# A change to a kernel

A Trainium2 kernel in raw Bass. Each change is traced through the code before it is run; then its result is given, and at the end why.

## The inputs

From the reference program:

~~~python
D_MODEL = 1024
BATCH = 1
SEQ = 256
DEPTH = 2
D_MIX = D_MODEL
N_GROUPS = 4
GROUP_WIDTH = D_MIX // N_GROUPS
HEAD_DIM = 64
N_HEADS_GROUP = GROUP_WIDTH // HEAD_DIM
CONF_KERNEL = 31
SHORT_KERNEL = 3
FFN_KERNEL = 3
D_FF = 2816
BLOCK_Q = 128
RET_CHUNK = 128
ROPE_BASE = 10000.0
NORM_EPS = 1e-6
N_IN_SLICES = 12
D_IN = N_IN_SLICES * GROUP_WIDTH
DEPTH_2 = 1
GRID_W = 64
CTX_LEN = 256
NH_M = 4
DQK_M = D_MODEL // 8
DV_M = D_MODEL // 4
MLSTM_CHUNK = 128
NH_D = 8
DH_D = D_MODEL // 16
Q_BLOCK = 128
N_EXPERTS = 32
TOP_K = 4
D_FF_2 = D_MODEL
SWIGLU_LIMIT = 7.0
SWIGLU_ALPHA = 1.702
EXPERT_BLOCK = 128
SPLIT_SIZES = (NH_M * DQK_M, NH_M * DQK_M, NH_M * DV_M, 4 * NH_M, NH_M * DV_M,
               NH_D * 2 * DH_D, NH_D * 2 * DH_D, NH_D * 2 * DH_D, D_MODEL, D_MODEL)
IN_COLS = sum(SPLIT_SIZES)
_drawn_inputs = setup_inputs
def setup_inputs(seed=0):
    out = dict(first_inputs(seed))
    for name, value in second_inputs(seed + 1).items():
        if name != "x":
            out[name + "_2"] = value
    return out
def setup_inputs(seed=0):
    import zlib
    import numpy as np
    out = dict(_drawn_inputs(seed))
    spreads = {}
    factors = {'conf_ln_b': 4.476,
     'ctx_2': 2.887,
     'ada_b_2': 4.112,
     'norm1_g_2': 8.0,
     'norm2_g_2': 6.953,
     'mlstm_gate_b_2': 2.72,
     'mlstm_norm_g_2': 8.0,
     'diff_lambda_2': 8.0,
     'diff_norm_g_2': 8.0,
     'router_b_2': 8.0,
     'exp_b1_2': 28.921,
     'exp_b2_2': 64.0,
     'final_norm_g_2': 8.979}
    for name, (base, spread) in spreads.items():
        noise = np.random.default_rng([zlib.crc32(name.encode()), seed]).standard_normal(out[name].shape)
        drawn = base * np.exp(spread * noise) if base else spread * noise
        out[name] = jnp.asarray(drawn.astype(out[name].dtype))
    for name, factor in factors.items():
        out[name] = (out[name] * factor).astype(out[name].dtype)
    return out
~~~

## The kernel

This version passes the check below. Parts that the changes do not touch are left out, as marked.

~~~python
from contextlib import ExitStack
import numpy as np
import concourse.bass as bass
from concourse import mybir
F32 = mybir.dt.float32
F32R = mybir.dt.float32r
ALU = mybir.AluOpType
ACT = mybir.ActivationFunctionType
AX = mybir.AxisListType.X
P = 128
T = 256
TT = T // P
D = 1024
KC = D // P
DEPTH = 2
GW = 256
HD = 64
NH = GW // HD
# ... lines 19 to 26 left out
XHAT_AT = 2526
CAT_AT = XHAT_AT + 2 * 2048
HALF = 2048
# ... lines 30 to 33 left out
UNIT = 1024
# ... lines 35 to 53 left out
def shape_constants():
    c = np.zeros((P, N_CONST), np.float32)
    def put(name, a):
        at, n = CONSTS[name]
        c[:, at:at + n] = np.asarray(a, np.float32).reshape(P, n)
    i = np.arange(P)
    put("ident", np.eye(P))
    put("ones", np.ones((P, P)))
    put("suffix", i[:, None] >= i[None, :])
    strict = (i[:, None] < i[None, :]).astype(np.float32)
    mask = np.concatenate([strict, np.ones((P, P)), strict], axis=1)
    put("sb_mask", mask)
    put("sb_neg", np.where(mask > 0, 0.0, -1e30))
    log_gamma = np.log1p(-np.exp2(-5.0 - np.arange(NH)))
# ... lines 68 to 72 left out
        decay.append(np.concatenate([diag, full, diag], axis=1) * SCALE)
    put("ret_decay", np.stack(decay, axis=1))
    inv = (np.float32(10000.0) ** (-np.arange(0, HD, 2, dtype=np.float32) / np.float32(HD))).astype(np.float32)
    pos = (i[:, None] + P * np.arange(TT)[None, :]).astype(np.float32)
    ang = (pos[:, :, None] * inv[None, None, :]).astype(np.float32)
    cos, sin = np.cos(ang), np.sin(ang)
    put("ret_cos", np.tile(np.concatenate([cos, cos], -1)[:, :, None, :], (1, 1, NH, 1)))
    put("ret_sin", np.tile(np.concatenate([-sin, sin], -1)[:, :, None, :], (1, 1, NH, 1)))
# ... lines 81 to 84 left out
LAYER_SLOTS += [("down", 5)]
assert 2 * len(LAYER_SLOTS) % RING == 0
LAYER_ROUNDS = 2 * len(LAYER_SLOTS) // RING
# ... lines 88 to 94 stand in the diff
    kind, g = LAYER_SLOTS[slot]
    if kind == "down":
        return ("D", 3) if n == len(UNITS) - 1 else None
    return ({"in": "s", "up": "U"}[kind], 2 * g + j // 2) if j % 2 else None
PASSES = [(0, 0), (0, 1), (1, 0)]
# ... lines 100 to 114 left out
ST = 2 * TT
S = ST * P
NHD, DHD = 8, 64
N_EXP, TOP_K = 32, 4
CAP = 64
PAIRS = N_EXP // 2
W_IN2_COLS = dict(mq=0, mk=512, mv=1024, gates=2048, mo=2064, dq=3088, dk=4112, dv=5136, pa=6160, pb=7184)
LAM_INIT = 0.2
LIMIT, ALPHA = 7.0, 1.702
# ... lines 124 to 130 stand in the diff
def shape_constants2():
    c = np.zeros((P, N_CONST2), np.float32)
    def put(name, a):
        at, n = CONSTS2[name]
        c[:, at:at + n] = np.asarray(a, np.float32).reshape(P, n)
    i = np.arange(P)
    d = i % DHD
    nf = DHD // 4
    inv = (np.float32(10000.0) ** (-np.arange(nf, dtype=np.float32) / np.float32(nf))).astype(np.float32)
    tok = np.arange(T)
# ... lines 141 to 143 left out
    put("rope_cos", np.cos(ang))
    put("rope_sin", np.where(first[:, None], -np.sin(ang), np.sin(ang)))
    partner = np.where(first, i + nf, i - nf)
    put("partner", partner[:, None] == i[None, :])
# ... lines 148 to 154 stand in the diff
B2_SLOTS += [("mv", 0), ("ada", 8), ("ada", 9), ("mv", 1), ("ada", 10), ("ada", 11), ("mo", 0), ("mo", 1)]
B2_SLOTS += [(k, g) for g in (0, 1) for k in ("dv", "dq", "dk")]
# ... lines 157 to 161 left out
for _n, (_kind, _s) in enumerate(B2_SLOTS):
# ... lines 163 to 178 left out
            ITEM_UNIT[_kind, _tiles * _s + _i] = ITEM_UNIT[_kind, _tiles * (_s + 1) - 1]
B2_BANKS = []
# ... lines 181 to 187 stand in the diff
B2_BANKS += [("ada", 10, 2), ("ada", 11, 0)] + [("mo", i, 4 + i) for i in range(4)]
B2_BANKS += [("mR", 10, 1), ("mR", 11, 2), ("MR", 0, 3)]
# ... lines 190 to 197 left out
B2_BANKS += _heads_banks()
for _g in (0, 1):
    B2_BANKS += [("dv", 4 * _g + i, i) for i in range(4)]
    if _g == 0:
        B2_BANKS += [("AT", i, 4 + i) for i in range(4)]
    B2_BANKS += [("dq", 4 * _g, 4), ("dk", 4 * _g, 5), ("rot", 4 * _g, 4)]
    for _h in range(4 * _g, 4 * _g + 4):
        B2_BANKS += [("S", 4 * _h + i, i) for i in range(4)]
        B2_BANKS += [("dq", _h + 1, 4), ("dk", _h + 1, 5)] if _h % 4 < 3 else []
        B2_BANKS += [("PT", 2 * _h, 7), ("PT", 2 * _h + 1, 6)]
        B2_BANKS += [("rot", _h + 1, 4)] if _h % 4 < 3 else []
        B2_BANKS += [("O", _h, 5)]
for _g in (0, 1):
    B2_BANKS += [("pa", 2 * _g, 4), ("pa", 2 * _g + 1, 5), ("pb", 2 * _g, 6), ("pb", 2 * _g + 1, 7)]
    B2_BANKS += [("BT", i, i) for i in range(4)] if _g == 0 else []
    B2_BANKS += [("wa", 2 * _g, 0), ("wa", 2 * _g + 1, 1), ("wb", 2 * _g, 2), ("wb", 2 * _g + 1, 3)]
B2_BANKS += [("Y", i, 4 + i) for i in range(4)]
B2_BANKS += [("R", i, i) for i in range(4)]
B2_BANKS += [("L", 0, 4), ("PC", 0, 5), ("CN", 0, 6), ("gT", 0, 7)]
B2_BANKS += [("YM", i, i) for i in range(4)]
MOE_BANKS = [("G", 0, 4), ("G", 1, 5), ("GLU", 0, 6), ("LIN", 0, 7), ("GLU", 1, 4), ("LIN", 1, 5),
             ("ST", 0, 6), ("AT2", 0, 7), ("OUT", 0, 4), ("OUT", 1, 5), ("AT2", 1, 6)]
PAIR_SLOTS = [("w1", x, q) for q in range(4) for x in (0, 1)] + [("w2", x, q) for q in range(2) for x in (0, 1)]
PLACE_OF_HALF = {s: i for i, s in enumerate((5, 6, 7, 8, 9, 10, 11, 3, 4, 0, 1, 2))}
PAIR_RING = 6
PACKED_KINDS = [slot for slot in B2_SLOTS if slot[0] not in ("ada", "wa", "wb", "wo")]
# ... lines 224 to 230 left out
B2_WHERE, B2_FILLS = bank_rounds(B2_BANKS)
# ... lines 232 to 241 left out
def build_program(nc, w, out):
    with ExitStack() as ctx:
        def sb(name, n, p=P):
            return ctx.enter_context(nc.sbuf_tensor(name, [p, n], F32))
# ... lines 246 to 256 stand in the diff
        work = sb("work", WORK)
        offset = [0]
# ... lines 259 to 312 left out
        def extra(n, *shape):
            at = extra_at[0]
            extra_at[0] += n
            assert extra_at[0] <= CAT_AT + 1024 + 4096
            return shaped(work[:, at:at + n], shape)
# ... lines 318 to 322 left out
        def at(start, n, *shape):
            assert start + n <= WORK
            return shaped(work[:, start:start + n], shape)
# ... lines 326 to 333 stand in the diff
            a, n = CONSTS2[name]
            return const2[:, a:a + n]
        flatten = lambda v: v.rearrange("p a b -> p (a b)")
        low, mid = 0, XHAT_AT + TT * D
# ... lines 338 to 344 stand in the diff
        m_v = at(high, ST * NHM * 258, ST, NHM, 258)
        m_kT = at(high + 4128, NHM * S, NHM, S)
# ... lines 347 to 350 left out
        decay = [at(low, 2 * ST * T, 2, ST * T), at(XHAT_AT, 2 * ST * T, 2, ST * T)]
# ... lines 352 to 354 left out
        d_kT = at(high, 4 * S, 4, S)
        d_v = at(high + 2048, ST * 512, ST, 512)
# ... lines 357 to 360 left out
        probs = at(low, 2048, 2, 2, S)
        b_row = xhat
        squares = at(low, 2 * D)
        b_outT = at(high, KC * T, KC, T)
        gate_a, gate_bb = at(low, 1024), at(low + 1024, 1024)
# ... lines 366 to 372 left out
        pick = at(mid + 1024, TT * P, TT, P)
# ... lines 374 to 377 left out
        actT = at(low, KC * P, KC, P)
        pick_e = at(low + 1024, P)
        gT = at(low + 1152, T)
# ... lines 381 to 394 left out
        passes = ctx.enter_context(nc.sbuf_tensor("passes", [P, 1], mybir.dt.int32))
        small = sb("small", 944)
# ... lines 397 to 405 left out
        gates = tiny(64, ST, 16)
        f_neg, f_abs, f_min, log_f = (tiny(32, ST * 2, 4) for _ in range(4))
        g_sub = tiny(32, ST, 8)
# ... lines 409 to 419 left out
        filled = [sem(f"bank{b}_filled") for b in range(8)]
        evacuated = [sem(f"bank{b}_evacuated") for b in range(8)]
        half_loaded = [sem(f"half_slot{s}_loaded") for s in range(RING)]
        expert_loaded = [sem(f"expert_slot{s}_loaded") for s in range(PAIR_RING)]
        hT_high_ready, w_high_ready, w_split, unit_used, product_ready, ff_high_ready, c_loaded = (
            sem(n) for n in ("hT_high_ready", "weights_high_ready", "weights_split", "unit_used", "ff_product_ready",
                             "ff_high_ready", "c_loaded"))
        slot_free = sem("slot_free")
        const_loaded, x_loaded, mix_par_loaded, ffn_par_loaded = (
            sem(n) for n in ("const_loaded", "x_loaded", "mix_par_loaded", "ffn_par_loaded"))
        zeros_ready, tables_loaded = sem("zeros_ready"), sem("tables_loaded")
        x_ready = sem("x_ready")
        act_step, dve_step = sem("act_step"), sem("dve_step")
        rms_ready, xhat_tile_ready, xhat_ready = (sem(n) for n in ("rms_ready", "xhat_tile_ready", "xhat_ready"))
        x_tile_ready, head_rms_ready = sem("x_tile_ready"), sem("head_rms_ready")
        sb_abs, sb_log, sb_soft, sb_arg, sb_attn = (
            sem(n) for n in ("sb_abs_ready", "sb_log_ready", "sb_soft_ready", "sb_arg_ready", "sb_attn_ready"))
        rq_ready, rk_ready, ret_var_ready, ret_std_ready, ret_ready = (
            sem(n) for n in ("rq_ready", "rk_ready", "ret_var_ready", "ret_std_ready", "ret_ready"))
        conf_ready, conf_sq_ready, conf_normed, conf_cat = (
            sem(n) for n in ("conf_conv_ready", "conf_sq_ready", "conf_normed", "conf_cat_ready"))
        sc_cat = sem("sc_cat_ready")
        tap_ready, silu_ready, ff_ready = (sem(n) for n in ("first_tap_ready", "silu_ready", "ff_ready"))
        out_stored = sem("out_stored")
        names = ("early_loaded ctx_loaded g_bias_loaded norm_row_loaded late_loaded siluc_ready scale1_ready ctx_hat_ready "
# ... lines 445 to 447 left out
        (early_loaded, ctx_loaded, g_bias_loaded, norm_row_loaded, late_loaded, siluc_ready, scale1_ready, ctx_hat_ready,
         gate_abs_ready, gate_log_ready, gate_ready, cummax_ready, m_neg_ready, decay_exp_ready,
         h_ready, h_normed, lam_sum_ready, lam_exp_ready, qk_ready, row_max_ready, probs_ready,
         attn_ready, b_normed, y_ready) = (sem(n) for n in names)
        pairs_step, mask_ready, exp_ready, gates_ready, passes_ready = (
            sem(n) for n in ("pairs_step", "chosen_ready", "exp_ready", "expert_gates_ready", "passes_ready"))
        b1_zeroed, picks_ready, sig_ready, hidden_ready, combined, out_ready = (
            sem(n) for n in ("b1_rows_zeroed", "picks_ready", "glu_sigmoid_ready", "hidden_ready", "pair_combined",
# ... lines 456 to 463 stand in the diff
            b, n = earlier_fills(key, l)
            pe.wait_ge(evacuated[b], n + 1)
            return psum[:, b, :]
        def take(eng, key, l):
            b, n = earlier_fills(key, l)
            eng.wait_ge(filled[b], n + 1)
            return psum[:, b, :]
        def after_evacuation(eng, key, l):
# ... lines 472 to 478 stand in the diff
            return half_place(h % RING)
        def slot_ready(pe, n, l, n_k):
# ... lines 481 to 488 left out
        def unit_weights(n, v):
            slot, j = UNITS[n]
            kind, g = LAYER_SLOTS[slot]
# ... lines 492 to 498 stand in the diff
            raw = half_place(h % RING)
            if n_k == KC:
                return raw.rearrange("p (k n) -> p k n", k=KC)[:, :, (j % 2) * P:(j % 2 + 1) * P], h
            at = j % (n_units // 2) * UNIT
            return raw[:, at:at + UNIT].rearrange("p (k n) -> p k n", k=n_k), h
# ... lines 504 to 510 left out
            slot, j = B2_UNITS[n]
            return 2 * slot + j // 2
        def unit_weights2(n, v):
# ... lines 514 to 520 stand in the diff
                return raw.rearrange("p (k n) -> p k n", k=KC)[:, :, (j % 2) * P:(j % 2 + 1) * P]
            return raw.rearrange("p (k n) -> p k n", k=4)[:, 2 * (j % 2):2 * (j % 2) + 2, :]
        def units_ahead(split, units):
# ... lines 524 to 529 left out
        def next_units(h):
            return ITEM_UNIT["dk", h + 1] if h % 4 < 3 else ITEM_UNIT["dk", h] + UNIT_BUFFERS
# ... lines 532 to 534 left out
        def slot_used(eng, l, n):
            kind, s = B2_SLOTS[n] if l == L2 else LAYER_SLOTS[n]
            last_item = {"ada": s, "wa": 2 * s + 1, "wb": 2 * s + 1}
# ... lines 538 to 555 left out
        def last_unit(kind, g):
            return max(n for n, (slot, _) in enumerate(UNITS) if LAYER_SLOTS[slot] == (kind, g))
        def ffn_stages(split, convolve, finish):
            n, pending, whole = MIX_UNITS, None, None
            for slot in range(8, len(LAYER_SLOTS)):
# ... lines 561 to 569 left out
                        if i == 3:
                            pending, whole = None, pending
                if kind == "up":
# ... lines 573 to 579 stand in the diff
            rows = expert_place(n).rearrange("p (k n) -> p k n", k=n_k)
            return lambda k, c0, c1: rows[:, k, c0:c1]
        def over_pairs(eng, pair):
# ... lines 583 to 601 left out
        def _(sp):
            def load_slot(l, n):
# ... lines 604 to 606 left out
                elif kind == "down":
                    pairs_ = w["ffn_down"][l]
                    two = [pairs_[2 * s + h] if s < 5 else pairs_[10, :, h * UNIT:(h + 1) * UNIT] for h in (0, 1)]
# ... lines 610 to 613 left out
                elif kind in ("ada", "wa", "wb"):
                    two = [w[{"ada": "ada_w_2", "wa": "w_branch_a_2", "wb": "w_branch_b_2"}[kind]][s, h] for h in (0, 1)]
# ... lines 616 to 637 left out
            def pair(it, j):
                for n, (kind, xx, q) in enumerate(PAIR_SLOTS):
# ... lines 640 to 642 left out
                    sp.dma_start(expert_place(n), src).then_inc(expert_loaded[n % PAIR_RING], 16)
# ... lines 644 to 649 left out
        def _(pool):
# ... lines 651 to 654 left out
            for dst, src in ((flatten(gate_w), w["gate_w_2"]),
# ... lines 656 to 659 left out
                pool.dma_start(dst, src).then_inc(early_loaded, 16)
# ... lines 661 to 677 left out
        def _(act):
# ... lines 679 to 696 left out
            def evac(key, l, out_, in_, func=ACT.Copy, **kw):
                nc.scalar.activation(out_, in_, func, **kw).then_inc(evacuated[bank_of(key)], 1)
# ... lines 699 to 710 left out
            def layer(l):
                n_step[0] = 0
                def split(n):
# ... lines 714 to 717 left out
                    nc.scalar.activation(unit_weights(n, 0), raw, ACT.Copy).then_inc(w_high_ready, 1)
# ... lines 719 to 747 left out
                evac(("s", 10), l, flat(sc_c), take(act, ("s", 10), l))
                act.wait_ge(sb_arg, l + 1)
                nc.scalar.activation(z, z, ACT.Exp).then_inc(sb_attn, 1)
                for c in (0, 1):
                    evac(("SB", c), l, catT[:, 2 + c, :], take(act, ("SB", c), l)[:, 0:T])
                after_evacuation(act, ("CM", 0), l)
                nc.scalar.activation(conf_sq, conf, ACT.Square).then_inc(conf_sq_ready, 1)
                evac(("CV", 0), l, conf_gate[:, 0, :], take(act, ("CV", 0), l)[:, 0:T], ACT.Sqrt,
# ... lines 756 to 764 left out
                evac(("RT", 0), l, flat(catT[:, 4:6, :]), take(act, ("RT", 0), l))
                split_until(MIX_UNITS + UNIT_BUFFERS - 1)
# ... lines 767 to 770 left out
                def first_tap(g, u):
# ... lines 772 to 774 left out
                    for c in (0, 1):
                        at = COL_FFN_W + (2 * FFC) * 2 + u * FFC + 2 * g + c
                        ins = nc.scalar.activation(taps[:, g % 2, 2 * u + c, :], b[:, c * T:(c + 1) * T],
                                                   ACT.Copy, scale=cols[:, at:at + 1])
# ... lines 779 to 782 left out
                def high_part(g):
# ... lines 784 to 786 left out
                    nc.scalar.activation(ffT_split[:, 0, 2 * (g % 4):2 * (g % 4) + 2, :], taps[:, g % 2, 0:2, :], ACT.Copy
# ... lines 788 to 791 left out
            def second():
# ... lines 793 to 797 left out
                def split(n):
                    if n >= UNIT_BUFFERS:
                        after_unit2(act, n - UNIT_BUFFERS)
                    half_ready(act, unit_half2(n), l)
                    nc.scalar.activation(unit_weights2(n, 0), unit_weights2(n, None), ACT.Copy).then_inc(w_high_ready, 1)
                split_until = units_ahead(split, B2_UNITS)
                def projected(key):
# ... lines 805 to 812 stand in the diff
                act.wait_ge(ctx_loaded, 16)
                act.wait_ge(xhat_ready, 2 * L2 + 1)
# ... lines 815 to 817 left out
                split_until(UNIT_BUFFERS - 1)
                for q in range(8):
                    key, v, t0, i = ("XT", 0, T, q) if q < 4 else ("CT", 1, 0, q - 4)
                    if i % 2 == 0:
                        b = take(act, (key, i), l)
                        if q >= 4:
                            act.wait_ge(u_ready, q - 3)
# ... lines 825 to 830 left out
                    nc.scalar.activation(uT_split[:, 0, 2 * i:2 * i + 2, t0:t0 + T],
                                         u_rows[:, i, :].rearrange("p (c t) -> p c t", c=2), ACT.Copy).then_inc(u_high_ready, 1)
                for i in (0, 1):
                    evac(("mq", i), l, flat(m_qT[:, 2 * i:2 * i + 2, :]), projected(("mq", i)), scale=DQK ** -0.5)
# ... lines 835 to 840 stand in the diff
                nc.scalar.activation(f_abs, f_abs, ACT.Ln, bias=1.0).then_inc(gate_log_ready, 1)
                for i in (0, 1):
                    evac(("mv", i), l, m_v[:, i, 0:2, 0:DV], projected(("mv", i)).rearrange("p (h e) -> p h e", h=2))
                for i in (2, 3, 4, 5, 6, 7):
                    evac(("mv", i), l, m_v[:, i % 4, 2 * (i // 4):2 * (i // 4) + 2, 0:DV],
# ... lines 846 to 848 left out
                for i in range(4):
                    evac(("mo", i), l, o_row[:, i % 2, 512 * (i // 2):512 * (i // 2 + 1)], projected(("mo", i)), ACT.Sigmoid)
# ... lines 851 to 865 left out
                def values(g):
                    for i in range(4 * g, 4 * g + 4):
                        evac(("dv", i), l, d_v[:, i % 4, :], projected(("dv", i)))
                def raws(h):
                    evac(("dq", h), l, raw[:, h % 2, 0:T], projected(("dq", h))[:, 0:T])
                    b = projected(("dk", h))
                    nc.scalar.activation(d_kT[:, h % 4, 0:T], b[:, 0:T], ACT.Copy)
                    evac(("dk", h), l, raw[:, h % 2, T:S], b[:, T:S])
                def softmax(h):
                    for t in range(TT):
                        act.wait_ge(row_max_ready, 2 * h + t + 1)
                        for m in (0, 1):
                            b = psum[:, bank_of(("S", 4 * h + 2 * t + m)), :]
                            ins = nc.scalar.activation(probs[:, t, m, :], b, ACT.Exp, bias=neg_max[:, t, m:m + 1],
                                                       scale=DHD ** -0.5, accum_out=row_sum[:, t, m:m + 1])
                            ins.then_inc(evacuated[bank_of(("S", 4 * h + 2 * t + m))], 1)
                def out_of(h):
                    for t in range(TT):
                        evac(("PT", 2 * h + t), l, aT[:, t, :], take(act, ("PT", 2 * h + t), l))
                def head_rows(h):
                    evac(("O", h), l, b_row[:, :, h * P:(h + 1) * P],
                         take(act, ("O", h), l)[:, 0:T].rearrange("p (t e) -> p t e", t=TT))
                for h in range(NHD):
                    if h % 4 == 0:
                        values(h // 4)
                        if h == 0:
                            for i in range(4):
                                evac(("AT", i), l, flat(a_outT[:, 2 * i:2 * i + 2, :]), take(act, ("AT", i), l))
# ... lines 894 to 952 left out
        def _(dve):
# ... lines 954 to 1004 left out
            def layer(l):
# ... lines 1006 to 1104 left out
                nc.vector.tensor_tensor(retg, b, wide(ret_mu), ALU.subtract).then_inc(evacuated[bank_of(("RO", 0))], 1)
# ... lines 1106 to 1119 left out
                split_until(MIX_UNITS + UNIT_BUFFERS - 1)
# ... lines 1121 to 1142 left out
                def low_part(g):
                    dve.wait_ge(ff_high_ready, l * 11 + (g + 1))
                    nc.vector.tensor_tensor(ffT_split[:, 1, 2 * (g % 4):2 * (g % 4) + 2, :], taps[:, g % 2, 0:2, :],
                                            ffT_split[:, 0, 2 * (g % 4):2 * (g % 4) + 2, :], ALU.subtract).then_inc(ff_ready, 1)
# ... lines 1147 to 1149 left out
            def second():
                n_step[0] = 0
                l = L2
                norm_g = cols2[:, 0:2 * KC].rearrange("p (a k) -> p a k", a=2)
# ... lines 1154 to 1161 stand in the diff
                                            ).then_inc(w_split, 1)
                split_until = units_ahead(split, B2_UNITS)
# ... lines 1164 to 1167 left out
                def spread_rows(n):
                    i = 0 if n < 6 else 1
                    cut = slice(512 * (n % 2), 512 * (n % 2) + 512)
                    b = take(dve, ("mR", n), l)
                    nc.vector.tensor_tensor(g_rows[:, i, cut], g_rows[:, i, cut], b, ALU.add
                                            ).then_inc(evacuated[bank_of(("mR", n))], 1)
# ... lines 1174 to 1191 left out
                split_until(UNIT_BUFFERS - 1)
                for q in range(8):
                    key, v, t0, i = ("XT", 0, T, q) if q < 4 else ("CT", 1, 0, q - 4)
                    if i % 2:
                        b = take(dve, (key, i), l)
                        if q >= 4:
                            dve.wait_ge(u_ready, q - 3)
# ... lines 1199 to 1203 left out
                    dve.wait_ge(u_high_ready, q + 1)
                    hi, lo = (uT_split[:, a, 2 * i:2 * i + 2, t0:t0 + T] for a in (0, 1))
                    nc.vector.tensor_tensor(lo, u_rows[:, i, :].rearrange("p (c t) -> p c t", c=2), hi, ALU.subtract
                                            ).then_inc(u_ready, 1)
                split_until(unit2("mv", 0, 1))
                ones_col = m_v[:, :, :, DV:DV + 1]
                step(nc.vector.memset(ones_col, 1.0), l, wait=False)
# ... lines 1211 to 1220 stand in the diff
                step(nc.vector.tensor_scalar(f_min, f_gate, 0.0, None, ALU.min), l)
                nc.vector.tensor_tensor(f_abs, f_gate, f_neg, ALU.max).then_inc(gate_abs_ready, 1)
# ... lines 1223 to 1225 left out
                nc.vector.tensor_tensor(log_f, f_min, f_abs, ALU.subtract).then_inc(gate_ready, 1)
# ... lines 1227 to 1230 left out
                nc.vector.tensor_tensor(g_sub.rearrange("p s (d h) -> p (s d) h", d=2), in_gate, f_sum, ALU.subtract
                                        ).then_inc(evacuated[bank_of(("F", 9))], 1)
                for d in (0, 1):
# ... lines 1234 to 1237 left out
                    nc.vector.tensor_scalar(cummax[d][0][:, at0:at0 + T], b[:, T:S], ctx_max[0:NHM, d:d + 1], None,
# ... lines 1239 to 1261 left out
                nc.vector.scalar_tensor_tensor(out=mn, in0=b, scalar=-1.0, in1=f_neg[:, 0:4, :],
                                               op0=ALU.mult, op1=ALU.subtract).then_inc(evacuated[bank_of(("MR", 0))], 1)
                after_evacuation(dve, ("MR", 0), l)
                nc.vector.tensor_scalar(m_neg, m_neg, 88.0, None, ALU.min).then_inc(m_neg_ready, 1)
                def decay_args(h):
# ... lines 1267 to 1269 left out
                    for d in (0, 1):
                        for st in range(ST):
                            g = g_sub[:, st, 4 * d + h:4 * d + h + 1]
                            ins = nc.vector.tensor_scalar(decay[h % 2][:, d, st * T:(st + 1) * T], b[:, d * T:(d + 1) * T],
                                                          g, 0.0, ALU.subtract, ALU.max)
                            if d == 0 or st < ST - 1:
# ... lines 1276 to 1340 left out
                def rope(h):
# ... lines 1342 to 1351 left out
                    for m in (0, 1):
                        rows = slice(64 * m, 64 * m + 64)
                        step(nc.vector.tensor_tensor(d_q[rows, 2 * (h % 4) + m, :], r[rows, 0:T], turned[rows, 0:T], ALU.add),
                             l, wait=False)
                    nc.vector.tensor_tensor(d_kT[:, h % 4, T:S], r[:, T:S], turned[:, T:S], ALU.add).then_inc(qk_ready, 1)
# ... lines 1357 to 1535 left out
        def _(pe):
            def mm(out_, lhsT, rhs, first=True, last=True):
                return nc.tensor.matmul(out_, lhsT, rhs, start=first, stop=last)
            def done(ins, key):
                ins.then_inc(filled[bank_of(key)], 1)
            def transposed(key0, l, n, rows=xhat, wait=True):
# ... lines 1542 to 1554 left out
            def transposed_pair(key, l, rows):
                b = fill(pe, key, l)
                for c in (0, 1):
                    for t in range(TT):
                        ins = nc.tensor.transpose(b[:, c * T + t * P:c * T + (t + 1) * P],
                                                  rows[:, t, c * P:(c + 1) * P], ident)
                done(ins, key)
            def diagonal_scores(key, l, keysT, queries, h):
                b = fill(pe, (key, h), l)
                mm(b[:, 0:T], keysT[:, h // 2, 0:P], queries[:, h, :])
                done(mm(b[:, T:DIAG], keysT[:, h // 2, P:T], queries[:, h, P:T]), (key, h))
            def tokens_down(key, l, n, lhs, ks, first, last, free):
                wt = slot_ready(pe, n, l, 4)
                for i in range(4):
                    t, half = divmod(i, 2)
                    for kk in ks:
                        ins = mm(psum[:, bank_of((key, i)), :], lhs[:, kk, t * P:(t + 1) * P],
                                 wt(kk % 4, half * 512, (half + 1) * 512), first and kk == ks[0], last and kk == ks[-1])
                    if last:
                        done(ins, (key, i))
                if free:
                    ins.then_inc(free, 1)
            def second():
# ... lines 1578 to 1593 left out
                def column_unit(b, kind, s, j, t0):
                    wu = next_unit(kind, s, j)
                    for k in range(KC):
                        for i, (a, v) in enumerate(PASSES):
                            ins = mm(b, wu[a][:, k, :], uT_split[:, v, k, t0:S], k + i == 0, k == KC - 1 and i == 2)
                    item = item_of_unit(n_unit[0] - 1)
                    ins.then_inc(filled[bank_of(item)] if item else unit_used, 1)
                def summed(b, lhs, rhs, n_k=KC):
                    for k in range(n_k):
                        ins = mm(b, lhs(k), rhs(k), k == 0, k == n_k - 1)
                    return ins
                pe.wait_ge(siluc_ready, 1)
                def ada_follow(n):
                    if n == 0:
                        pe.wait_ge(early_loaded, 96)
                    after_evacuation(pe, ("ada", n), l)
                    rows = ada_rows[:, n % 2, :]
                    if n in (4, 5, 10, 11):
                        b = fill(pe, ("mR", n), l)
                        done(mm(b, cst2("spread"), rows), ("mR", n))
                    else:
                        i, j = (0, n) if n < 4 else (1, n - 6)
                        b = psum[:, bank_of(("mT", i)), :]
                        if j == 0:
# ... lines 1618 to 1624 stand in the diff
                    for n in ns:
                        wt = next_slot("ada", n)
                        b = fill(pe, ("ada", n), l)
                        for k in range(KC):
                            q = k % 4
                            ins = mm(b[32 * q:32 * q + 32, :], siluc[:, k, :], wt(k, 0, 512), k < 4, k >= 4)
                        done(ins, ("ada", n))
                ada(0, 1)
                ada_follow(0)
                ada(2)
                ada_follow(1)
                ada(3)
# ... lines 1637 to 1641 left out
                pe.wait_ge(u_ready, 4)
# ... lines 1643 to 1646 left out
                        column_unit(b[:, c * T:(c + 1) * T], "mq", 0, 2 * i + c, T)
                ada(4, 5)
                pe.wait_ge(u_ready, 8)
# ... lines 1650 to 1662 stand in the diff
                    for j in range(4):
                        wu = next_unit(key, s, j)
                        for i, st in enumerate(tiles):
                            item = (key, len(tiles) * s + i)
                            b = fill(pe, item, l) if j == 0 else psum[:, bank_of(item), :]
                            for k in (0, 1):
                                for q, (a, v) in enumerate(PASSES):
                                    ins = mm(b, uT_split[:, v, 2 * j + k, st * P:(st + 1) * P], wu[a][:, k, :],
                                             j + k + q == 0, j == 3 and k == 1 and q == 2)
                            if j == 3:
                                done(ins, item)
                        if j < 3:
# ... lines 1675 to 1680 stand in the diff
                b = fill(pe, ("F", 9), l)
                prefix = cst2("prefix")
                for st in range(ST):
                    terms = [(s_, ones) for s_ in range(st)] + [(st, prefix)]
                    for n, (s_, tri) in enumerate(terms):
                        mm(b[:, 8 * st:8 * st + 4], tri, log_f[:, 2 * s_, :], n == 0, n == len(terms) - 1)
                    whole = [0, 1] if st >= TT else []
                    later = [s_ for s_ in range(st + 1, TT if st < TT else ST)]
                    terms = [(s_, ones) for s_ in whole + later] + [(st, suffix)]
                    for n, (s_, tri) in enumerate(terms):
                        ins = mm(b[:, 8 * st + 4:8 * st + 8], tri, log_f[:, 2 * s_ + 1, :], n == 0,
                                 n == len(terms) - 1)
                done(ins, ("F", 9))
                after_evacuation(pe, ("F", 9), l)
                for d in (0, 1):
                    b = fill(pe, ("GT", d), l)
                    for st in range(ST):
                        ins = nc.tensor.transpose(b[0:NHM, st * P:(st + 1) * P], g_sub[:, st, 4 * d:4 * d + 4], ident)
                    done(ins, ("GT", d))
                ada_follow(6)
                ada_follow(7)
                ada(8, 9)
                token_rows("mv", 1, range(ST))
                ada_follow(8)
                ada_follow(9)
                ada(10, 11)
# ... lines 1707 to 1712 left out
                for t in range(TT):
                    for d in (0, 1):
                        i = 2 * t + d
                        at_ = P * (1 - d) + t * P
                        ins = nc.tensor.transpose(b[:, 4 * i:4 * i + 4], cummax[d][0][:, at_:at_ + P], ident[0:NHM, 0:NHM])
                done(ins, ("MR", 0))
                for i in (0, 1):
                    after_evacuation(pe, ("mq", i), l)
                def m_scores(h):
                    b = fill(pe, ("MB", h), l)
                    pick_h = ident[0:NHM, h:h + 1].broadcast_to([NHM, P])
                    for d in (0, 1):
                        ins = mm(b[:, d * T:(d + 1) * T], pick_h, cummax[d][0][:, P * (1 - d):P * (1 - d) + T])
                    done(ins, ("MB", h))
                    after_evacuation(pe, ("mk", h), l)
                    for q in (0, 1):
                        b = fill(pe, ("QK", 2 * h + q), l)
                        for c in (0, 1):
                            st = 2 * q + c
                            ins = mm(b[:, c * T:(c + 1) * T], m_kT[:, h, st * P:(st + 1) * P], m_qT[:, h, :])
                        done(ins, ("QK", 2 * h + q))
# ... lines 1734 to 1858 left out
                def part_mm(b, xx, lhs, rhs, first=False, last=False):
                    rows = slice(CAP * xx, CAP * (xx + 1))
# ... lines 1861 to 1893 left out
                    done(nc.tensor.transpose(b[:, P:T], pick_gated[:, 1, :], ident), ("ST", 0))
# ... lines 1895 to 1928 left out
            def layer(l):
# ... lines 1930 to 1987 left out
                for c in (0, 1):
                    b = fill(pe, ("SB", c), l)
                    for h in (2 * c, 2 * c + 1):
                        rows = slice((h % 2) * HD, (h % 2 + 1) * HD)
# ... lines 1992 to 2017 left out
                for n in range(MIX_UNITS, len(UNITS)):
# ... lines 2019 to 2029 left out
                    else:
                        kk = 4 * g + j
# ... lines 2032 to 2057 left out
    return np.ascontiguousarray(np.concatenate([chunks(inputs[n]) for n in names], axis=2))
def pack_cols2(inputs):
    ada = np.asarray(inputs["ada_b_2"])[0].reshape(6, D)[[0, 1, 3, 4]].reshape(-1)
# ... lines 2061 to 2079 left out
def pack_weights(inputs):
# ... lines 2081 to 2086 left out
    gates = w_in2[:, W_IN2_COLS["gates"]:W_IN2_COLS["gates"] + 16]
# ... lines 2088 to 2109 left out
~~~

## The check

Each version is built for the chip and then run in the instruction-level simulator with its race detector on. The run must end, and the outputs must be finite and agree with the reference within bounds. A version can fail by a data race, a semaphore race, a deadlock, NaN or inf, wrong values, a read of memory that it has not written, or a refusal by the build. The simulator fills memory that was never written with NaN and refuses most reads of bytes that still belong to an earlier tile.

## Change 1, to the kernel above

~~~diff
--- before.py
+++ after.py
@@ -88,7 +88,7 @@
 MIX_UNITS = 24
 UNITS = [(n, j) for n, _slot in enumerate(LAYER_SLOTS) if _slot[0] != "out" for j in range(2 if _slot == ("down", 5) else 4)]
 UNIT_BUFFERS = 3
-GATE_SPLIT = 2 * KC * 16
+WEIGHTS_AT = 0
 assert len(UNITS) % UNIT_BUFFERS == 0
 def item_of_layer_unit(n):
     slot, j = UNITS[n]
@@ -124,7 +124,7 @@
 CONSTS2 = {}
 _at = 0
 for _name, _n in (("rope_cos", T), ("rope_sin", T), ("partner", P), ("prefix", P), ("before", P), ("iota", CAP),
-                  ("pick", 2), ("spread", P)):
+                  ("pick", 16), ("spread", P)):
     CONSTS2[_name] = (_at, _n)
     _at += _n
 N_CONST2 = _at
@@ -148,7 +148,7 @@
     put("prefix", i[:, None] <= i[None, :])
     put("before", i[:, None] < i[None, :])
     put("iota", np.tile(np.arange(CAP), (P, 1)))
-    put("pick", (i % 32)[:, None] == np.arange(2)[None, :])
+    put("pick", (i % 32)[:, None] == np.arange(16)[None, :])
     put("spread", np.tile((i % 32 == 0)[:, None], (1, P)))
     return c
 B2_SLOTS = [("ada", n) for n in range(4)] + [("mq", 0), ("ada", 4), ("ada", 5), ("mk", 0), ("ada", 6), ("ada", 7)]
@@ -181,7 +181,7 @@
 B2_BANKS += [("ada", 0, 0), ("ada", 1, 1), ("mT", 0, 2), ("ada", 2, 0), ("ada", 3, 1)]
 B2_BANKS += [("XT", i, i) for i in range(4)] + [("CT", i, 4 + i) for i in range(4)]
 B2_BANKS += [("mq", 0, 0), ("mq", 1, 1), ("ada", 4, 6), ("ada", 5, 7)] + [("mk", h, 2 + h) for h in range(4)]
-B2_BANKS += [("mg", 0, 6), ("mR", 4, 0), ("mR", 5, 1), ("ada", 6, 2), ("ada", 7, 3)]
+B2_BANKS += [("mg", 0, 6), ("mR", 4, 0), ("mR", 5, 1), ("gates", 0, 2), ("ada", 6, 2), ("ada", 7, 3)]
 B2_BANKS += [("mv", i, 4 + i) for i in range(4)]
 B2_BANKS += [("F", 9, 0), ("GT", 0, 1), ("GT", 1, 2), ("mT", 1, 3), ("ada", 8, 0), ("ada", 9, 1)]
 B2_BANKS += [("mv", 4 + i, 4 + i) for i in range(4)]
@@ -246,11 +246,11 @@
         def sem(name):
             return ctx.enter_context(nc.semaphore(name))
         psum = ctx.enter_context(nc.psum_tensor("psum", [P, 8, 512], F32))
-        with (nc.sbuf_tensor("split_weights", [P, GATE_SPLIT + UNIT_BUFFERS * 2 * UNIT], F32R) as split_w,
+        with (nc.sbuf_tensor("split_weights", [P, WEIGHTS_AT + UNIT_BUFFERS * 2 * UNIT], F32R) as split_w,
               nc.sbuf_tensor("split_rows", [P, 2 * (KC + 8) * T], F32R) as split_x):
             pass
         assert UNIT_BUFFERS * 2 * UNIT + 2 * (KC + 8) * T == 7 * HALF
-        slots = sb("slots", GATE_SPLIT + 12 * HALF)
+        slots = sb("slots", WEIGHTS_AT + 12 * HALF)
         const = sb("const", N_CONST)
         x_row = sb("x_row", TT * D)
         stats = sb("stats", 64)
@@ -326,8 +326,9 @@
         ctx_row = extra(TT * D, TT, D)
         const2 = extra(N_CONST2)
         cols2 = extra(2 * KC + 4 * KC)
-        gate_w = extra(KC * 16, KC, 16)
-        gate_b = extra(16)
+        gate_rows = extra(KC * 16 + 16)
+        gate_w = gate_rows[:, 0:KC * 16].rearrange("p (k n) -> p k n", k=KC)
+        gate_b = gate_rows[:, KC * 16:]
         lam_row = extra(4 * DHD, 4, DHD)
         router_b = extra(N_EXP)
         def cst2(name):
@@ -338,7 +339,8 @@
         ada_rows = at(CAT_AT, 1024, 2, 512)
         uT_split = split_x[:, :].rearrange("p (s k t) -> p s k t", s=2, k=KC)
         u_rows = at(low, 4 * 512, 4, 512)
-        gate_w_split = split_w[:, 0:GATE_SPLIT].rearrange("p (s k n) -> p s k n", s=2, k=KC)
+        u_parts = uT_split.bitcast(F32)
+        gate_parts = at(low, 512)
         high = CAT_AT + 1024 + 4096
         g_rows = at(WORK - 2048, 2048, 2, D)
         top = WORK - 2048
@@ -456,8 +458,7 @@
                              "out_ready"))
         expert_slot_free, expert_load_claimed = sem("expert_slot_free"), sem("expert_load_claimed")
         L2 = DEPTH
-        u_high_ready, u_ready, gate_w_high, gate_w_ready = (
-            sem(n) for n in ("u_high_ready", "u_ready", "gate_weights_high_ready", "gate_weights_split"))
+        u_high_ready, u_ready = sem("u_high_ready"), sem("u_ready")
         def bank_of(key):
             return earlier_fills(key, 0)[0]
         def fill(pe, key, l):
@@ -472,7 +473,7 @@
             b, n = earlier_fills(key, l)
             eng.wait_ge(evacuated[b], n + 2)
         def half_place(s):
-            at = GATE_SPLIT + HALF * PLACE_OF_HALF[s]
+            at = WEIGHTS_AT + HALF * PLACE_OF_HALF[s]
             return slots[:, at:at + HALF]
         def half_ready(eng, h, l):
             eng.wait_ge(half_loaded[h % RING], 16 * (l * LAYER_ROUNDS + (h // RING + 1)))
@@ -492,7 +493,7 @@
             rows = kind == "in" and 2 * g + j // 2 in ROW_SLICES
             n_k = 1 if kind == "down" else 4 if rows else KC
             if v is not None:
-                at = GATE_SPLIT + (2 * (n % UNIT_BUFFERS) + v) * UNIT
+                at = WEIGHTS_AT + (2 * (n % UNIT_BUFFERS) + v) * UNIT
                 return split_w[:, at:at + UNIT].rearrange("p (k n) -> p k n", k=n_k)
             n_units = sum(s == slot for s, _ in UNITS)
             h = 2 * slot + j // (n_units // 2)
@@ -514,7 +515,7 @@
             slot, j = B2_UNITS[n]
             columns = B2_SLOTS[slot][0] in COLUMN_SLOTS
             if v is not None:
-                at_ = GATE_SPLIT + (2 * (n % UNIT_BUFFERS) + v) * UNIT
+                at_ = WEIGHTS_AT + (2 * (n % UNIT_BUFFERS) + v) * UNIT
                 return split_w[:, at_:at_ + UNIT].rearrange("p (k n) -> p k n", k=KC if columns else 2)
             raw = half_place(unit_half2(n) % RING)
             if columns:
@@ -573,7 +574,7 @@
                     assert pending is None
                     pending = g
         def expert_place(n):
-            at = GATE_SPLIT + 2 * HALF * (n % PAIR_RING)
+            at = WEIGHTS_AT + 2 * HALF * (n % PAIR_RING)
             return slots[:, at:at + 2 * HALF]
         def expert_slot(pe, it, n, n_k):
             pe.wait_ge(expert_loaded[n % PAIR_RING], 16 * (2 * it) + 16 * (n // PAIR_RING + 1))
@@ -805,8 +806,6 @@
                     split_until(ITEM_UNIT[key] + 2)
                     return take(act, key, l)
                 rms_of_x(l, 2 * L2 + 1)
-                act.wait_ge(early_loaded, 96)
-                nc.scalar.activation(gate_w_split[:, 0], gate_w, ACT.Copy).then_inc(gate_w_high, 1)
                 def ada_rows_out(*ns):
                     for n in ns:
                         evac(("ada", n), l, ada_rows[:, n % 2, :], take(act, ("ada", n), l))
@@ -835,6 +834,7 @@
                 ada_rows_out(4, 5)
                 for h in range(NHM):
                     evac(("mk", h), l, m_kT[:, h, :], projected(("mk", h)))
+                evac(("mg", 0), l, gate_parts, take(act, ("mg", 0), l))
                 ada_rows_out(6, 7)
                 act.wait_ge(gate_abs_ready, 1)
                 step(nc.scalar.activation(f_abs, f_abs, ACT.Exp, scale=-1.0), l)
@@ -1154,8 +1154,6 @@
                 ada_b = cols2[:, 2 * KC:6 * KC].unsqueeze(2).broadcast_to([P, 4 * KC, 2])
                 dve.wait_ge(early_loaded, 96)
                 step(nc.vector.tensor_copy(iota, cst2("iota")), l, wait=False)
-                dve.wait_ge(gate_w_high, 1)
-                nc.vector.tensor_tensor(gate_w_split[:, 1], gate_w, gate_w_split[:, 0], ALU.subtract).then_inc(gate_w_ready, 1)
                 def split(n):
                     dve.wait_ge(w_high_ready, DEPTH * len(UNITS) + n + 1)
                     nc.vector.tensor_tensor(unit_weights2(n, 1), unit_weights2(n, None), unit_weights2(n, 0), ALU.subtract
@@ -1211,10 +1209,10 @@
                 for d in (0, 1):
                     for i in (0, 1):
                         step(nc.vector.memset(cummax[d][i], 0.0), l, wait=False)
-                b = take(dve, ("mg", 0), l)[:, 0:ST * 16].rearrange("p (s n) -> p s n", n=16)
+                b = take(dve, ("gates", 0), l)[:, 0:ST * 16].rearrange("p (s n) -> p s n", n=16)
                 nc.vector.tensor_tensor(gates, b, gate_b.unsqueeze(1).broadcast_to([P, ST, 16]), ALU.add
-                                        ).then_inc(evacuated[bank_of(("mg", 0))], 1)
-                after_evacuation(dve, ("mg", 0), l)
+                                        ).then_inc(evacuated[bank_of(("gates", 0))], 1)
+                after_evacuation(dve, ("gates", 0), l)
                 by_dir = gates.rearrange("p s (d g h) -> p (s d) g h", d=2, g=2)
                 in_gate, f_gate = by_dir[:, :, 0, :], by_dir[:, :, 1, :]
                 step(nc.vector.tensor_scalar(f_neg, f_gate, -1.0, None, ALU.mult), l, wait=False)
@@ -1618,7 +1616,7 @@
                             fill(pe, ("mT", i), l)
                         for c in range(4):
                             at_ = 8 * j + 2 * c
-                            ins = mm(b[:, at_:at_ + 2], rows[:, c * P:(c + 1) * P], cst2("pick"))
+                            ins = mm(b[:, at_:at_ + 2], rows[:, c * P:(c + 1) * P], cst2("pick")[:, 0:2])
                         if j == 3:
                             done(ins, ("mT", i))
                 def ada(*ns):
@@ -1650,13 +1648,13 @@
                 skip_slot("mk", 0)
                 for h in range(NHM):
                     column_unit(fill(pe, ("mk", h), l), "mk", 0, h, 0)
-                pe.wait_ge(gate_w_ready, 1)
                 b = fill(pe, ("mg", 0), l)
-                for st in range(ST):
-                    for k in range(KC):
-                        for i, (a, v) in enumerate(PASSES):
-                            ins = mm(b[:, 16 * st:16 * st + 16], uT_split[:, v, k, st * P:(st + 1) * P],
-                                     gate_w_split[:, a, k, :], k + i == 0, k == KC - 1 and i == 2)
+                for kk in (0, 1):
+                    for v in (0, 1):
+                        for q in range(4):
+                            k = 4 * kk + q
+                            ins = mm(b[32 * q:32 * q + 32, :], gate_rows[:, 16 * k:16 * k + 32], u_parts[:, v, k, 0:S],
+                                     kk + v == 0, kk + v == 2)
                 done(ins, ("mg", 0))
                 def token_rows(key, s, tiles):
                     skip_slot(key, s)
@@ -1675,6 +1673,11 @@
                             ins.then_inc(unit_used, 1)
                 ada_follow(4)
                 ada_follow(5)
+                after_evacuation(pe, ("mg", 0), l)
+                b = fill(pe, ("gates", 0), l)
+                for st in range(ST):
+                    ins = mm(b[:, 16 * st:16 * st + 16], gate_parts[:, st * P:(st + 1) * P], cst2("pick"))
+                done(ins, ("gates", 0))
                 ada(6, 7)
                 token_rows("mv", 0, range(ST))
                 pe.wait_ge(gate_ready, 1)
~~~

### Trace

1. The hunks, in order.
- `GATE_SPLIT` (2*8*16 = 256 words) becomes `WEIGHTS_AT = 0`.
- "pick" grows from 2 to 16 columns, in layout and contents.
- `("gates", 0, 2)` enters bank 2 between mk 0 and ada 6.
- `split_weights` and `slots` shrink by 256 words.
- `gate_rows` is 144 words, with `gate_w` and `gate_b` as its slices.
- `gate_w_split` goes; `u_parts` and `gate_parts` (work words 0..511) appear.
- Two semaphores go.
- Five base offsets are renamed.
- ACT loses the gate split and gains the evacuation of mg; DVE loses its subtract and takes gates instead of mg.
- PE slices pick for mT, computes mg in fp32 on four column strips, and adds a second matmul group for gates.

2. Layout. `slots` is now 12*2048 words. The aliases `split_w` (6144 words) and `split_x` (8192) total 14336 = 7*2048, as asserted, so with base 0 they cover places 0..6. Every printed user moved by the same 256. Places 7..11 belong to halves 3, 4, 0, 1, 2. The aliasing is unchanged in relative terms.

3. Extra area. N_CONST2 goes from 1090 to 1104. The gate block was 128+16 and is now 144. Growth is 14 words (56 bytes) against 1024 bytes freed in `slots`. The start of `extra_at` is left out, so the total for its assert cannot be formed.

4. Does the new mg product compute the gates? For kk=0, v=0, q=0..3, k is 0..3, with `start` true into partitions 0..31, 32..63, 64..95 and 96..127. In the middle, kk=0, v=1 and kk=1, v=0 give kk+v=1: accumulate. Last, kk=1, v=1 on k=4..7 gives 2: stop. Strip q holds k=q and k=q+4, high plus low parts. Each strip is its own quadrant, and the Trainium skill's PSUM page says `first_mm` clears only the quadrants written, so four open groups in one bank do not disturb each other. The output is 32 by 512 fp32, exactly one bank.

5. The stationary slice is `16*k:16*k+32`: 16 true columns and 16 of the next block. At k=7 it is 112..143, within 144, and its tail is `gate_b`. Rows 16..31 of each strip are therefore unwanted. Could they leak? `pick` is `(i % 32) == n` for n=0..15, so those rows have weight zero, which is harmless if they are finite. PE waited `early_loaded` for 96 at `ada_follow(0)`; DVE's printed wait before its earlier use of `gate_b` is the same 96. The full DMA list is left out, but six loads of 16 match const2, cols2, gate_w, gate_b, lam_row and router_b.

6. The second product: for st=0, partitions 0..127 of `gate_parts[:, 0:128]` are contracted with pick [128,16], giving tokens by 16 in columns 0..15. st=3 gives columns 48..63. The four strips sum to all eight k. DVE reads 0:64 as `(s n)` with n=16, the old layout. The weights are now unrounded fp32, so precision does not fall. mT uses pick columns 0..1, whose values are unchanged.

7. Operands: `gate_rows` and `u_parts` are both F32 in SBUF. `uT_split.bitcast(F32)` keeps 4-byte elements and the shape. All 512 tokens of both parts are written before `u_ready` reaches 8, which PE waits for before mk.

8. Could `gate_parts` overwrite live words? It lies on `u_rows` i=0. ACT writes it after `filled` of mg, hence after PE saw `u_ready` 8; each DVE subtract that raises it waited for ACT's copy through `u_high_ready`. Both readers are finished. `decay[0]`, also at low, is written by DVE after taking gates, and PE's reads of `gate_parts` precede that fill. m_scores still uses `cummax[d][0]` while decay lives, so that one should not be at low; the places of `cummax[d][1]` and m_qT are left out.

9. PE's read of `gate_parts`: `after_evacuation(pe, ("mg", 0), l)` waits `evacuated[6]`, incremented by ACT's activation on completion. All 128 rows of the bank were written by the strips. The read is closed.

10. Banks. Bank 2 runs mk 0 (ACT evacuates), gates (DVE evacuates), ada 6 (ACT evacuates). PE order is ada_follow(4), (5), gates, ada(6, 7), matching the table. Each fill waits for the previous evacuation, so increments of `evacuated[2]` by two engines are ordered. Bank 6 runs ada 4, mg, then mv 2, with mg now evacuated by ACT.

11. Is there a new cycle? PE at gates needs ACT past mk 2 and mk 3, whose `projected` splits units up to 7+2 = 9. Units 8 and 9 are mv slot 10, half 20. With a ring of 5 (50 layer halves), half 20 reuses half 15, from mk slot 7, already consumed. Half 21 reuses half 16, ada 6, which PE runs only after gates. If SP waited for both before issuing half 20, this would hang. The issuing lines are left out; semaphores per half and `two` by h point to independent halves. DVE's `split_until(unit2("mv", 0, 1))` is also unit 9: its buffer needs unit 6, an mk unit PE has finished. No printed line forms a cycle.

12. Removed waits. ACT loses `early_loaded` 96 together with its copy of `gate_w`, which stood behind it; DVE keeps its own. `gate_w_high` and `gate_w_ready` guarded only the removed split buffer. `split(n)` keeps its `w_high_ready` wait.

13. Weighing: arithmetic, quadrant groups, bank order and reuse of low all close on printed lines. The riskiest access is PE's read of `gate_parts`, closed by `after_evacuation(pe, ("mg", 0), l)`. The residual risk is the half 20 load against ada 6 and unseen users of low. The forecast is that it should pass.

Verdict before the run: it passes the check (chance of passing: 82 in 100).

### Result

The version passed the check. It also gave the right result on a Trainium2 chip.

## Why change 1 passed

A near version read memory that it had not written, or went out of bounds:

~~~text
RuntimeError: Attempt to read data for sbuf tensor slots (id: 8) accessed memory that's potentially conflicting with
  - split_rows (line 250, 
~~~

From that version to this one:

~~~diff
--- before.py
+++ after.py
@@ -340,5 +340,5 @@
         uT_split = split_x[:, :].rearrange("p (s k t) -> p s k t", s=2, k=KC)
         u_rows = at(low, 4 * 512, 4, 512)
-        u_parts = slots[:, WEIGHTS_AT + UNIT_BUFFERS * 2 * UNIT:WEIGHTS_AT + 7 * HALF].rearrange("p (s k t) -> p s k t", s=2, k=KC)
+        u_parts = uT_split.bitcast(F32)
         gate_parts = at(low, 512)
         high = CAT_AT + 1024 + 4096
~~~

The likeliest break was the name under which PE reads the normalised rows. `split_weights` and `split_rows` are opened in a `with` that closes at once, and `slots` then covers the same bytes. `uT_split`, a view of `split_x`, is what ACT and DVE write.

The near version read `slots[:, WEIGHTS_AT + UNIT_BUFFERS * 2 * UNIT:WEIGHTS_AT + 7 * HALF]`, words 6144 to 14335. Those are the 8192 words of `split_rows`. The simulator refused a read of `slots` in conflict with `split_rows`. The only differing line, `u_parts = uT_split.bitcast(F32)`, keeps the reader under the writer's tensor and changes only the element type. The rule, that bytes belong to the tensor that last wrote them, comes from the check and the message. The addresses are the same, so the near version likely gives the same data on a chip (not run).

The rest holds too. Each of the four `b[32 * q:32 * q + 32, :]` outputs is its own quadrant, and the Trainium skill's PSUM page says `first_mm` clears only the quadrants written. `after_evacuation(pe, ("mg", 0), l)` orders ACT's write of `gate_parts` before PE's read.

The trace in hindsight. The forecast was right. Step 7 touched the deciding line, saying `gate_rows` and `u_parts` "are both F32 in SBUF", but did not ask under which tensor the bytes were written; step 13 named `gate_parts` as the riskiest read instead. One count is false: step 1, "Five base offsets are renamed"; apart from the two allocations there are four, in `half_place`, `unit_weights`, `unit_weights2` and `expert_place`. Step 3 (start of `extra_at`), step 5 (which six loads), step 8 (places of `cummax` and `m_qT`) and step 11 (ring size and SP's issuing lines) rested on left-out lines. The pass settles for the simulator that the space assert holds and that no deadlock or conflict arises there; the chip result shows right values on its run.

To carry over. When a change adds an fp32 read of bytes held in aliased SBUF tensors, check that the new view is derived from the tensor through which they were written, as `uT_split.bitcast(F32)` is, and not from another tensor at the same address.
